# A change to a kernel

A Trainium2 kernel in raw Bass. Each change is traced through the code before it is run; then its result is given, and at the end why.

## The inputs

From the reference program:

~~~python
D_MODEL = 2048
BATCH = 1
SEQ = 256
DEPTH = 1
HEAD_DIM = 128
Q_BLOCK = 128
NEG = -1e30
FORCE = 1e9
EPS = 1e-6
MOBA_HEADS = 8
MOBA_BLOCK = 256
MOBA_TOPK = 3
MOBA_WIDTH = MOBA_HEADS * HEAD_DIM
NSA_HEADS = 8
NSA_KV_HEADS = 2
NSA_GROUP = NSA_HEADS // NSA_KV_HEADS
NSA_CMP_LEN = 32
NSA_CMP_STRIDE = 16
NSA_SLC_BLOCK = 64
NSA_TOPN = 8
NSA_WINDOW = 512
NSA_WIDTH = NSA_HEADS * HEAD_DIM
NSA_KV_WIDTH = NSA_KV_HEADS * HEAD_DIM
GLA_HEADS = 4
GLA_DK = 128
GLA_DV = 256
GLA_RANK = 16
GLA_TAU = 16.0
GLA_CHUNK = 64
GLA_KEY_WIDTH = GLA_HEADS * GLA_DK
GLA_WIDTH = GLA_HEADS * GLA_DV
N_BRANCH = 3
IN_SPLITS = (MOBA_WIDTH, MOBA_WIDTH, MOBA_WIDTH,
             NSA_WIDTH, 6 * NSA_KV_WIDTH, 3 * NSA_HEADS,
             GLA_KEY_WIDTH, GLA_KEY_WIDTH, GLA_WIDTH,
             GLA_RANK, GLA_WIDTH,
             N_BRANCH * D_MODEL)
IN_WIDTH = sum(IN_SPLITS)
MOE_GROUPS = 4
MOE_EXPERTS_PER_GROUP = 8
MOE_EXPERTS = MOE_GROUPS * MOE_EXPERTS_PER_GROUP
MOE_TOPK = 2
def setup_inputs(seed: int = 0) -> dict:
    key = jax.random.key(seed)
    ks = jax.random.split(key, 24)
    L = DEPTH
    def nrm(k, shape, scale):
        return jax.random.normal(k, shape, jnp.float32) * scale
    return {
        'x': nrm(ks[0], (BATCH, SEQ, D_MODEL), 1.0),
        'norm1_g': 1.0 + nrm(ks[1], (L, D_MODEL), 0.02),
        'w_in': nrm(ks[2], (L, D_MODEL, IN_WIDTH), D_MODEL ** -0.5),
        'nsa_cmp_pe': nrm(ks[3], (L, 2, NSA_CMP_LEN, HEAD_DIM), 0.1),
        'nsa_cmp_w1': nrm(ks[4], (L, 2, NSA_CMP_LEN * HEAD_DIM, HEAD_DIM), (NSA_CMP_LEN * HEAD_DIM) ** -0.5),
        'nsa_cmp_w2': nrm(ks[5], (L, 2, HEAD_DIM, HEAD_DIM), HEAD_DIM ** -0.5),
        'gla_wa': nrm(ks[6], (L, GLA_RANK, GLA_KEY_WIDTH), GLA_RANK ** -0.5),
        'gla_ba': nrm(ks[7], (L, GLA_KEY_WIDTH), 0.02),
        'gla_norm_g': 1.0 + nrm(ks[8], (L, GLA_DV), 0.02),
        'w_br_moba': nrm(ks[9], (L, MOBA_WIDTH, D_MODEL), MOBA_WIDTH ** -0.5),
        'w_br_nsa': nrm(ks[10], (L, NSA_WIDTH, D_MODEL), NSA_WIDTH ** -0.5),
        'w_br_gla': nrm(ks[11], (L, GLA_WIDTH, D_MODEL), GLA_WIDTH ** -0.5),
        'w_out': nrm(ks[12], (L, D_MODEL, D_MODEL), D_MODEL ** -0.5),
        'norm2_g': 1.0 + nrm(ks[13], (L, D_MODEL), 0.02),
        'router_group_w': nrm(ks[14], (L, D_MODEL, MOE_GROUPS), D_MODEL ** -0.5),
        'router_group_b': nrm(ks[15], (L, MOE_GROUPS), 0.01),
        'router_expert_w': nrm(ks[16], (L, D_MODEL, MOE_EXPERTS), D_MODEL ** -0.5),
        'router_expert_b': nrm(ks[17], (L, MOE_EXPERTS), 0.01),
        'expert_w_gate': nrm(ks[18], (L, MOE_EXPERTS, D_MODEL, MOE_FF), D_MODEL ** -0.5),
        'expert_w_up': nrm(ks[19], (L, MOE_EXPERTS, D_MODEL, MOE_FF), D_MODEL ** -0.5),
        'expert_w_down': nrm(ks[20], (L, MOE_EXPERTS, MOE_FF, D_MODEL), MOE_FF ** -0.5),
        'final_norm_g': 1.0 + nrm(ks[21], (D_MODEL,), 0.02),
    }
def setup_inputs(seed=0):
    import zlib
    import numpy as np
    out = dict(_drawn_inputs(seed))
    spreads = {}
    factors = {'gla_ba': 8.0,
     'gla_norm_g': 15.165,
     'router_group_b': 64.0,
     'router_expert_b': 24.459,
     'final_norm_g': 7.653,
     'nsa_cmp_pe': 5.072,
     'norm2_g': 3.544}
    for name, (base, spread) in spreads.items():
        noise = np.random.default_rng([zlib.crc32(name.encode()), seed]).standard_normal(out[name].shape)
        drawn = base * np.exp(spread * noise) if base else spread * noise
        out[name] = __import__('jax').numpy.asarray(drawn.astype(out[name].dtype))
    for name, factor in factors.items():
        out[name] = (out[name] * factor).astype(out[name].dtype)
    return out
~~~

## The kernel

This version passes the check below. Parts that the changes do not touch are left out, as marked.

~~~python
from contextlib import ExitStack
import concourse.bass as bass
from concourse import mybir
from concourse.alu_op_type import AluOpType as ALU
F32 = mybir.dt.float32
F32R = mybir.dt.float32r
I32 = mybir.dt.int32
ACT = mybir.ActivationFunctionType
AX_X = mybir.AxisListType.X
P = 128
T = 256
TT = T // P
D = 2048
KT = D // P
# ... lines 15 to 19 left out
CMP_LEN, CMP_STRIDE = 32, 16
NCMP = (T - CMP_LEN) // CMP_STRIDE + 1
# ... lines 22 to 25 left out
NE, GROUPS = 32, 4
EPG = NE // GROUPS
FF = 512
FT = FF // P
SLOTS = 64
NPAIR = NE // 2
W = 512
# ... lines 33 to 40 left out
UK, CW = 8, 256
USIZE = UK * CW
N_CG = D // CW
FM_COLS = ([C_GQ, C_GQ + CW, C_GK, C_GK + CW] + [C_MQ + CW * i for i in range(8)]
           + [C_NQ + CW * i for i in range(4)]
           + [C_NKV, C_NKV + CW, C_NKV + 2 * CW, C_NKV + 4 * CW])
TM_COLS = ([C_MV + CW * i for i in range(4)] + [C_GV + CW * i for i in range(4)]
# ... lines 48 to 51 left out
TM_KS, TM_VW, TM_GG = 8, 9, 10
CMP_AFTER = 10
N_CMPU = 4
U_TM = 2 * N_FM
U_MG = U_TM + 2 * N_TM
U_WO = U_MG + 9 * N_CG
U_END = U_WO + 2 * N_CG
# ... lines 59 to 61 left out
def load_of(u):
    return u + min(max(u - U_CMP, 0), N_CMPU)
# ... lines 64 to 88 left out
        for half in range(2):
# ... lines 90 to 123 left out
def build(nc, x, norm1_g, w_in, cmp_pe, cmp_w1, cmp_w2, gla_wa, gla_ba, gla_norm_g, w_br_moba, w_br_nsa,
          w_br_gla, w_out, norm2_g, rg_w, rg_b, re_w, re_b, e_gate, e_up, e_down, final_g, out):
    SCHED = schedule()
    with ExitStack() as ctx:
        def sb(name, shape, dt=F32):
            return ctx.enter_context(nc.sbuf_tensor(name, shape, dt))
        def sem(name):
            return ctx.enter_context(nc.semaphore(name))
# ... lines 132 to 140 left out
        ps = ctx.enter_context(nc.psum_tensor("ps", [P, 8, 512], F32))
# ... lines 142 to 148 left out
        def ar(a, n, parts=P):
            return at(AR0 + a, n, parts)
        def sm(a, n, parts=P):
            return at(SM0 + a, n, parts)
        ident = at(ID0, P)
        xs = at(XS0, TT * D).rearrange("p (a d) -> p a d", a=TT)
        h2 = at(HB0, TT * D).rearrange("p (a d) -> p a d", a=TT)
# ... lines 156 to 158 left out
        FM0 = RAW0 + 3 * USIZE
# ... lines 160 to 219 left out
        ss2, r2 = sm(5824, 4), sm(5828, 4)
        npass_f = sm(5832, 4)
# ... lines 222 to 224 left out
        gusb = sm(4096, 512)
        hmid = sm(4608, 256).rearrange("p (j s) -> p j s", j=FT)
        Sb = sm(4864, 256).rearrange("p (a s) -> p a s", a=TT)
        Gb = sm(5120, 256).rearrange("p (a s) -> p a s", a=TT)
        STb = sm(5376, 256)
# ... lines 230 to 236 stand in the diff
        rbb = sm(4928, 36)
        jm = sm(4964, NE)
        lg = sm(4996, 72).rearrange("p (a n) -> p a n", a=TT)
        em = sm(5068, 64).rearrange("p (a n) -> p a n", a=TT)
        oh1 = sm(5132, 64).rearrange("p (a n) -> p a n", a=TT)
        t64 = sm(5196, 64).rearrange("p (a n) -> p a n", a=TT)
        oh2 = sm(5260, 64).rearrange("p (a n) -> p a n", a=TT)
        goh = sm(5324, 8).rearrange("p (a n) -> p a n", a=TT)
        t8 = sm(5332, 8).rearrange("p (a n) -> p a n", a=TT)
        rs = sm(5340, 40).rearrange("p (i a) -> p i a", a=TT)
        M = sm(5380, 64).rearrange("p (a n) -> p a n", a=TT)
        UN = KT * W
# ... lines 249 to 255 stand in the diff
        s_ssx, s_ms, s_sq = sem("s_ssx"), sem("s_ms"), sem("s_sq")
        s_dve, s_act, s_pl, s_tmp = sem("s_dve"), sem("s_act"), sem("s_pl"), sem("s_tmp")
        s_xn, s_rowT, s_rowC = sem("s_xn"), sem("s_rowT"), sem("s_rowC")
        s_xT, s_hhi, s_hlo = sem("s_xT"), sem("s_hhi"), sem("s_hlo")
        s_wsh, s_wsl = sem("s_wsh"), sem("s_wsl")
        s_smp, s_sma, s_gaT, s_gaTc, s_z = sem("s_smp"), sem("s_sma"), sem("s_gaT"), sem("s_gaTc"), sem("s_z")
        s_y, s_e, s_ln = sem("s_y"), sem("s_e"), sem("s_ln")
        s_raw = [sem(f"s_raw{i}") for i in range(3)]
        s_hi, s_lo, s_use, s_cmpu = sem("s_hi"), sem("s_lo"), sem("s_use"), sem("s_cmpu")
        s_ev = sem("s_ev")
        s_gD, s_gE, s_gG, s_lv, s_gA = sem("s_gD"), sem("s_gE"), sem("s_gG"), sem("s_lv"), sem("s_gA")
        s_S, s_nb, s_exp, s_P, s_T, s_PT, s_V, s_O = (
            sem(n) for n in ("s_S", "s_nb", "s_exp", "s_P", "s_T", "s_PT", "s_V", "s_O"))
        s_flat, s_hid4, s_cmps, s_hid, s_cmp2, s_kvc = (
            sem(n) for n in ("s_flat", "s_hid4", "s_cmps", "s_hid", "s_cmp2", "s_kvc"))
        s_gpv, s_gsq, s_gcp, s_gms, s_grt, s_on, s_gtr, s_ogT = (
            sem(n) for n in ("s_gpv", "s_gsq", "s_gcp", "s_gms", "s_grt", "s_on", "s_gtr", "s_ogT"))
        s_ohi, s_olo = sem("s_ohi"), sem("s_olo")
        s_sig, s_mrg, s_mhi, s_mlo = sem("s_sig"), sem("s_mrg"), sem("s_mhi"), sem("s_mlo")
# ... lines 275 to 284 stand in the diff
            sem(n) for n in ("s_G", "s_Sm", "s_tr", "s_silu", "s_mid", "s_ST", "s_STc"))
        s_dn, s_osb, s_sc, s_add = sem("s_dn"), sem("s_osb"), sem("s_sc"), sem("s_add")
        s_gf, s_ssf, s_msf, s_sqf, s_y1, s_out = (
            sem(n) for n in ("s_gf", "s_ssf", "s_msf", "s_sqf", "s_y1", "s_out"))
        x_v = x.rearrange("b (a p) d -> (b a) p d", p=P)
        out_v = out.rearrange("b (a p) d -> (b a) p d", p=P)
        win_v = w_in[0].rearrange("(k p) n -> p k n", p=P)
        wout_v = w_out[0].rearrange("(k p) n -> p k n", p=P)
# ... lines 293 to 296 left out
        down_v = e_down.rearrange("a e (p j) n -> (a e) p j n", j=FT)
        def slot_of(u):
            return u % 3
        block = ctx.enter_context(nc.Block())
        @block.sync
        def _(sp):
            for t in range(TT):
                sp.dma_start(xs[:, t, :], x_v[t]).then_inc(s_x[t], 16)
# ... lines 305 to 309 left out
            def load_unit(slot, src):
                sp.dma_start(raw[:, slot], src).then_inc(s_raw[slot], 16)
            def win_unit(col, half):
                return win_v[:, UK * half:UK * half + UK, col]
            for u in range(U_CMP + 1):
                g, half = u // 2, u % 2
                col = (FM_COLS + TM_COLS)[g]
                if u >= 3:
                    sp.wait_ge(s_lo, u - 2)
                load_unit(u % 3, win_unit(slice(col, col + CW), half))
                if u == 2:
                    sp.dma_start(wa, gla_wa[0]).then_inc(s_const, 16)
                    sp.dma_start(w2, cmp_w2[0].rearrange("c d o -> d c o")).then_inc(s_const, 16)
                    sp.dma_start(gng, gla_norm_g[0].partition_broadcast(P)).then_inc(s_const, 16)
            for i in range(N_CMPU):
                p = U_CMP + 1 + 2 * i
                if i == 0:
                    sp.wait_ge(s_lo, U_CMP - 1)
                else:
                    sp.wait_ge(s_lo, U_CMP + i)
# ... lines 330 to 332 left out
                col = (FM_COLS + TM_COLS)[u // 2]
                if i == 0:
                    sp.wait_ge(s_lo, U_CMP)
# ... lines 336 to 338 left out
            for u in range(U_CMP + 1 + N_CMPU, U_MG):
                col = (FM_COLS + TM_COLS)[u // 2]
                if u == U_CMP + 2 + N_CMPU:
                    sp.wait_ge(s_cmpu, N_CMPU)
                else:
                    sp.wait_ge(s_lo, u - 2 if u > U_CMP + 2 + N_CMPU else u - 1)
                load_unit(load_of(u) % 3, win_unit(slice(col, col + CW), u % 2))
            for bi, branch in enumerate(BRANCH_ORDER):
                with sp.Fori(1, N_CG + 1) as m1:
                    for i in range(3):
                        sp.wait_ge(s_lo, m1 * 3 + (U_MG + 3 * N_CG * bi + i - 5))
                        if i < 2:
                            load_unit((U_MG + N_CMPU + i) % 3,
# ... lines 352 to 392 stand in the diff
                for q in range(2):
                    for h in range(2):
# ... lines 395 to 426 stand in the diff
            def link(ins):
                done[0] += 1
                ins.then_inc(s_pl, 1)
                pool.wait_ge(s_pl, done[0])
            link(nc.gpsimd.memset(ident, 0.0))
            nc.gpsimd.affine_select(out=ident, in_=ident, compare_op=ALU.not_equal, fill=1.0,
                                    base=0, pattern=[[-1, P]], channel_multiplier=1).then_inc(s_ident, 1)
# ... lines 434 to 438 left out
            for t in range(TT):
                for m, fill in ((cadd, NEG), (cmul, 0.0)):
                    nc.gpsimd.affine_select(out=m[:, t], in_=m[:, t], compare_op=ALU.is_ge, fill=fill,
                                            base=t * P - CMP_LEN + 1, pattern=[[-CMP_STRIDE, NCMP]],
# ... lines 443 to 453 left out
            pool.wait_ge(s_use, U_WO)
            nc.gpsimd.iota(jm, pattern=[[1, NE]], base=-64, channel_multiplier=0,
                           allow_small_or_imprecise_dtypes=True).then_inc(s_rc, 1)
            nc.gpsimd.iota(iota, pattern=[[1, SLOTS]], base=0,
                           channel_multiplier=0, allow_small_or_imprecise_dtypes=True).then_inc(s_rc, 1)
            nc.gpsimd.memset(ones, 1.0).then_inc(s_rc, 1)
            link(nc.gpsimd.memset(tri, 1.0))
            nc.gpsimd.affine_select(out=tri, in_=tri, compare_op=ALU.is_gt, fill=0.0, base=0,
                                    pattern=[[1, P]], channel_multiplier=-1).then_inc(s_rc, 1)
        N_MASKS = 1 + 2 * TT + LEVELS - 1
        @block.tensor
        def _(pe):
            mm = nc.tensor.matmul
# ... lines 467 to 480 left out
            pe.wait_ge(s_hlo, KT // 2)
# ... lines 482 to 489 left out
            def fm_unit(slot, bank, half, ah=None, al=None, whole=False):
# ... lines 491 to 500 left out
                return last.then_inc(s_use, 1)
            def tm_unit(slot, bank, half, ah, al):
                for t in range(TT):
                    for k in range(UK):
                        kk = UK * half + k
                        q = slice(t * P, t * P + P)
                        last = mm3(ps[:, bank, t * CW:t * CW + CW], ah[:, kk, q], al[:, kk, q],
                                   whi[:, slot, k], wlo[:, slot, k],
                                   t == 0 and k == 0 and half == 0, t == 1 and k == UK - 1 and half == 1)
                return last.then_inc(s_use, 1)
# ... lines 511 to 607 left out
            for step in SCHED:
# ... lines 609 to 631 left out
                elif step[0] == "tm":
                    _, g, half = step
                    G = N_FM + g
                    pe.wait_ge(s_lo, 2 * G + half + 1)
# ... lines 636 to 693 left out
            for bi in (1, 2):
                def gate_step(m, s):
                    pe.wait_ge(s_mrg, m - 1)
                    for part in range(3):
                        mg_unit(m * 3 + (U_MG + part), slot_of(U_MG + part), s, part, ohi[bi], olo[bi])
                pe.wait_ge(s_olo, bi + 1)
                with pe.Fori(bi * (N_CG // 2), (bi + 1) * (N_CG // 2)) as j:
                    for s in range(2):
                        gate_step(j * 2 + s, s)
            mh = merged_hi[:, :].rearrange("p (k t) -> p k t", k=KT)
# ... lines 704 to 739 stand in the diff
            mm(ps[:, 1, NE:2 * NE], ones, M[:, 0], start=True, stop=False)
# ... lines 741 to 746 stand in the diff
                for k in range(8 * half, 8 * half + 8):
                    o = ps[:, 2 + k // 4, (k % 4) * P:(k % 4 + 1) * P]
                    for t in range(TT):
                        last = mm(o, h2[:, t, :].rearrange("p (c k) -> p k c", k=KT)[:, k], Gb[:, t],
                                  start=t == 0, stop=t == TT - 1)
                last.then_inc(s_xg, 1)
            def scatter(m, t):
                if t == 0:
# ... lines 755 to 761 stand in the diff
                for h in range(2):
                    u = (2, 0)[par] + h
                    pe.wait_ge(s_u[u], uses * 32 + 32)
                    if h == 0 and par == 0:
# ... lines 766 to 768 left out
                    for j in range(8):
                        k = 8 * h + j
                        xk = xgT[:, k, par * SLOTS:par * SLOTS + SLOTS]
                        mm(ps[0:SLOTS, 0, :], xk, unit_g[u][:, j], start=k == 0, stop=k == KT - 1)
                        a = mm(ps[SLOTS:P, 0, :], xk, unit_u[u][:, j], start=k == 0, stop=k == KT - 1)
                    a.then_inc(s_gu0 if h == 0 else s_gu, 1)
            def turn_gate_up(n):
                pe.wait_ge(s_gus, n + 1)
                for j in range(FT):
# ... lines 778 to 791 stand in the diff
                n = m * 2
                gate_up(n, 0, uses, m)
                if not first:
                    scatter(m - 1, 0)
# ... lines 796 to 806 stand in the diff
                    gather(m + 1, 1)
                pe.wait_ge(s_Sm, m + 1)
                for t in range(TT):
# ... lines 810 to 820 stand in the diff
                with pe.Fori(1, NPAIR - 1) as i:
                    pair(base + i, q * NPAIR + i, False, False)
                pair(base + (NPAIR - 1), q * NPAIR + (NPAIR - 1), False, True)
                for t in range(TT):
                    scatter(base + (NPAIR - 1), t)
        @block.scalar
        def _(act):
            done = [0]
            def link(ins):
                done[0] += 1
                ins.then_inc(s_act, 1)
                act.wait_ge(s_act, done[0])
            A = nc.scalar.activation
            for t in range(TT):
                act.wait_ge(s_x[t], 16)
                A(ar(TM0 + 2048 * t, D), xs[:, t, :], ACT.Square, accum_out=ssx[:, t:t + 1]).then_inc(s_ssx, 1)
# ... lines 837 to 839 left out
            A(cols3, ps[:, 3, 0:84], ACT.Copy).then_inc(s_rowC, 1)
            act.wait_ge(s_rowC, 1)
            act.wait_ge(s_wsm, 32)
            A(wsm_hi, wsm, ACT.Copy).then_inc(s_wsh, 1)
# ... lines 844 to 848 left out
            def high_part(u, slot, rslot, uses):
                act.wait_ge(s_raw[rslot], uses * 16 + 16)
                if not (isinstance(u, int) and u < 3):
                    act.wait_ge(s_use, u - 2)
                A(whi[:, slot], raw[:, rslot], ACT.Copy).then_inc(s_hi, 1)
            def high_part_at(u):
                high_part(u, u % 3, load_of(u) % 3, load_of(u) // 3)
            def evac_fm(g, gi):
                act.wait_ge(s_use, g * 2 + 2)
                A(fm_flat[:, bass.ds(g * 512, 512)], ps[:, gi, :], ACT.Copy).then_inc(s_ev, 1)
# ... lines 859 to 862 left out
            A(smT, ps[0:40, 3, 0:T], ACT.Copy).then_inc(s_sma, 1)
# ... lines 864 to 874 left out
            for step in SCHED:
# ... lines 876 to 894 left out
                elif step[0] == "tm" and step[2] == 1:
# ... lines 896 to 898 left out
                    dst, c = ((mv, g) if g < 4 else (gv, g - 4) if g < 8 else (kv35, g - 8) if g < TM_GG
                              else (gg, g - TM_GG))
                    A(dst[:, :, c * CW:c * CW + CW], ps[:, G % 3, :].rearrange("p (a n) -> p a n", a=TT),
                      ACT.Silu if g >= TM_GG else ACT.Copy).then_inc(s_ev, 1)
                elif step[0] == "cmp1":
                    if step[1] == N_CMPU - 1:
                        act.wait_ge(s_cmpu, N_CMPU)
                        A(hid4, ps[:, 3, 0:2 * P], ACT.Copy).then_inc(s_hid4, 1)
# ... lines 907 to 910 left out
                elif step[0] == "cmp3":
                    act.wait_ge(s_cmp2, 1)
                    A(kcT, ps[:, 3, 0:30], ACT.Copy)
                    A(vc, ps[0:NCMP, 3, 64:64 + 2 * P].rearrange("p (g n) -> p g n", g=KVH), ACT.Copy).then_inc(s_kvc, 1)
                elif step[0] == "S":
# ... lines 916 to 919 left out
                    A(aP[u % 2][:, 0:P], ps[:, 6, 0:P], ACT.Exp, bias=b[:, 0:1], scale=SCALE,
                      accum_out=su[u % 2][:, 0:1])
                    last = A(aP[u % 2][:, P:3 * P], ps[:, 6, P:3 * P], ACT.Exp, bias=b[:, 1:2], scale=SCALE,
                             accum_out=su[u % 2][:, 1:2])
# ... lines 924 to 936 left out
                elif step[0] == "gpv":
# ... lines 938 to 942 left out
                    A(junk256, oraw[:, 2 * h + 1], ACT.Square, accum_out=ssg[:, 2 * h + 1:2 * h + 2]).then_inc(s_gsq, 1)
# ... lines 944 to 946 left out
                elif step[0] == "gtr":
                    h = step[1]
                    act.wait_ge(s_gtr, h + 1)
                    A(ogT[:, 2 * h:2 * h + 2].rearrange("p b t -> p (b t)"), ps[:, 5, :], ACT.Copy).then_inc(s_ogT, 1)
                elif step[0] == "osplit":
# ... lines 952 to 956 left out
                    if b == 2:
                        act.wait_ge(s_use, U_MG + 3 * N_CG)
                    A(ohi[b][:, :], osrc[b], ACT.Copy).then_inc(s_ohi, 1)
                elif step[0] == "mg" and step[2] == 2:
                    m = step[1]
                    act.wait_ge(s_use, U_MG + 3 * m + 3)
# ... lines 963 to 965 left out
            for bi in (1, 2):
                with act.Fori(bi * (N_CG // 2), (bi + 1) * (N_CG // 2)) as j:
                    for s in range(2):
                        m = j * 2 + s
                        for part in range(3):
                            i = 3 * s + part + 2
                            high_part(j * 6 + (U_MG + i), (U_MG + i) % 3, (U_MG + N_CMPU + i) % 3,
                                      j * 2 + (U_MG + N_CMPU + i) // 3)
                        act.wait_ge(s_use, m * 3 + (U_MG + 3))
                        act.wait_ge(s_mrg, m - 1)
                        A(sg[s], ps[:, 2 * s, :], ACT.Sigmoid).then_inc(s_sig, 1)
                        if bi == 2:
# ... lines 978 to 993 stand in the diff
            act.wait_ge(s_route, 1)
            npass = act.value_load(npass_i[0:1, 0:1], min_val=1, max_val=T // SLOTS)
            def copy_xg(m):
                act.wait_ge(s_xg, m * 2 + 1)
                A(xgT[:, 0:8].rearrange("p k s -> p (k s)"), ps[:, 2:4, :].rearrange("p a n -> p (a n)"),
                  ACT.Copy).then_inc(s_xgA, 1)
            def copy_gu(n):
                act.wait_ge(s_gu, n + 1)
                A(gusb, ps[:, 0, :], ACT.Copy).then_inc(s_gus, 1)
            def silu(n):
                act.wait_ge(s_tr, n + 1)
                tr = ps[:, 1, :].rearrange("p (j two s) -> p j two s", two=2, s=SLOTS)
                A(hmid, tr[:, :, 0], ACT.Silu).then_inc(s_silu, 1)
            def copy_out(n, par):
                act.wait_ge(s_dn, n + 1)
                o = osb[par * SLOTS:par * SLOTS + SLOTS]
                A(o[:, 0:1024], ps[0:SLOTS, 6:8, :].rearrange("p a n -> p (a n)"), ACT.Copy)
                A(o[:, 1024:D], ps[SLOTS:P, 6:8, :].rearrange("p a n -> p (a n)"), ACT.Copy).then_inc(s_osb, 1)
            def pair(m, last_of_pass):
# ... lines 1013 to 1021 left out
                A(STb, ps[:, 0, 0:T], ACT.Copy).then_inc(s_STc, 1)
                copy_out(n + 1, 1)
            with act.Fori(0, npass) as q:
                base = q * NPAIR
                copy_xg(base)
# ... lines 1027 to 1035 stand in the diff
        def _(dve):
            done = [0]
            v = nc.vector
            def link(ins):
# ... lines 1040 to 1050 stand in the diff
            dve.wait_ge(s_wsh, 1)
            v.tensor_tensor(wsm_lo, wsm, wsm_hi.bitcast(F32), ALU.subtract).then_inc(s_wsl, 1)
            dve.wait_ge(s_rowC, 1)
            for i in range(KT // 2):
                dve.wait_ge(s_hhi, i + 1)
# ... lines 1056 to 1060 left out
            def rest(u, slot, rslot):
                dve.wait_ge(s_hi, u + 1)
                v.tensor_tensor(wlo[:, slot], raw[:, rslot], whi[:, slot].bitcast(F32), ALU.subtract).then_inc(s_lo, 1)
# ... lines 1064 to 1081 left out
            def level_product(lv):
# ... lines 1083 to 1089 left out
                v.scalar_tensor_tensor(out=o1, in0=d1, scalar=SCALE, in1=halves(qflat, H)[1],
                                       op0=ALU.mult, op1=ALU.mult).then_inc(s_gG, 1)
            for step in SCHED:
# ... lines 1093 to 1151 left out
                elif step[0] == "S":
# ... lines 1153 to 1163 left out
                    v.tensor_scalar(b_[:, 0:n], m_[:, 0:n], -SCALE, 1e28, ALU.mult, ALU.min).then_inc(s_nb, 1)
# ... lines 1165 to 1194 left out
                elif step[0] == "gms":
                    dve.wait_ge(s_gsq, GH)
                    v.tensor_scalar(ssg, ssg, 1.0 / GDV, EPS, ALU.mult, ALU.add).then_inc(s_gms, 1)
# ... lines 1198 to 1216 left out
                elif step[0] == "mg" and step[2] == 2:
                    m = step[1]
                    dve.wait_ge(s_sig, m + 1)
                    v.tensor_tensor(merged_flat[:, 512 * m:512 * m + 512], sg[m % 2],
                                    ps[:, 2 * (m % 2) + 1, :], ALU.mult).then_inc(s_mrg, 1)
            for bi in (1, 2):
                with dve.Fori(bi * (N_CG // 2), (bi + 1) * (N_CG // 2)) as j:
                    for s in range(2):
# ... lines 1225 to 1229 left out
                        q = bass.ds(j * 1024 + (s * 512 - N_CG * bi * 512), 512)
                        v.tensor_tensor(sg[s], sg[s], ps[:, 2 * s + 1, :], ALU.mult).then_inc(s_tmp, 1)
                        dve.wait_ge(s_tmp, m - (N_CG - 1))
                        v.tensor_tensor(merged_flat[:, q], merged_flat[:, q], sg[s], ALU.add).then_inc(s_mrg, 1)
                        if bi == 2:
# ... lines 1235 to 1259 stand in the diff
                link(v.tensor_reduce(mxv, vals, AX_X, ALU.max))
                link(v.tensor_tensor(oh, vals, bc(mxv, n), ALU.is_equal))
                link(v.tensor_tensor(tmp, oh, jm[:, 0:n].unsqueeze(1).to_broadcast([P, TT, n]), ALU.mult))
                link(v.tensor_reduce(mnv, tmp, AX_X, ALU.min))
# ... lines 1264 to 1271 stand in the diff
            gx = [goh[:, t].unsqueeze(2).to_broadcast([P, GROUPS, EPG]) for t in range(TT)]
            for t in range(TT):
                ins = v.tensor_tensor(em[:, t].rearrange("p (g e) -> p g e", g=GROUPS),
                                      el[:, t].rearrange("p (g e) -> p g e", g=GROUPS), gx[t], ALU.mult)
            link(ins)
            link(v.tensor_scalar(oh1[:, :, 0:GROUPS], goh, -1.0, -NEG, ALU.add, ALU.mult))
# ... lines 1278 to 1298 left out
            link(v.tensor_scalar(t64, M, -1.0, 1e6, ALU.add, ALU.mult))
            link(v.tensor_tensor(posm, ps[:, 1, 0:2 * NE].rearrange("p (a e) -> p a e", a=TT), t64, ALU.add))
            link(v.tensor_reduce(rs[:, 10, 0:1], ps[:, 1, 2 * NE:3 * NE], AX_X, ALU.max))
            link(v.tensor_scalar(rs[:, 11, 0:1], rs[:, 10, 0:1], float(SLOTS), 1.0, ALU.is_gt, ALU.add))
            for k in range(2, T // SLOTS):
# ... lines 1304 to 1310 stand in the diff
            def make_g(e):
                for par in range(2):
                    for t in range(TT):
                        ins = v.tensor_scalar(Gb[:, t, par * SLOTS:par * SLOTS + SLOTS], iota,
                                              posm[:, t, bass.ds(e + par, 1)], None, ALU.is_equal)
# ... lines 1316 to 1327 left out
            def middle(n):
                dve.wait_ge(s_silu, n + 1)
                tr = ps[:, 1, :].rearrange("p (j two s) -> p j two s", two=2, s=SLOTS)
                v.tensor_tensor(hmid, hmid, tr[:, :, 1], ALU.mult).then_inc(s_mid, 1)
            def adds(m, t):
                for c in range(4):
                    dve.wait_ge(s_sc, m * 8 + (4 * t + c + 1))
                    xc = xs[:, t, c * W:c * W + W]
                    v.tensor_tensor(xc, xc, ps[:, 2 + c, :], ALU.add).then_inc(s_add, 1)
# ... lines 1337 to 1350 left out
            with dve.Fori(0, npass) as q:
                base = q * NPAIR
# ... lines 1353 to 1355 left out
                pair(base, 0, True, False)
                with dve.Fori(1, NPAIR - 1) as i:
                    pair(base + i, i * 2, False, False)
                pair(base + (NPAIR - 1), NE - 2, False, True)
                for t in range(TT):
# ... lines 1361 to 1371 stand in the diff
_OUTS = [((1, 256, 2048), 'float32')]
def kernel(**inputs):
    import numpy as _np
    import concourse.bacc as _bacc
# ... lines 1376 to 1389 left out
~~~

## The check

Each version is built for the chip and then run in the instruction-level simulator with its race detector on. The run must end, and the outputs must be finite and agree with the reference within bounds. A version can fail by a data race, a semaphore race, a deadlock, NaN or inf, wrong values, a read of memory that it has not written, or a refusal by the build. The simulator fills memory that was never written with NaN and refuses most reads of bytes that still belong to an earlier tile.

## Change 1, to the kernel above

~~~diff
--- before.py
+++ after.py
@@ -230,7 +230,8 @@
         iota = sm(5632, SLOTS)
         posm = sm(5696, 64).rearrange("p (a e) -> p a e", a=TT)
         wgt = sm(5760, 64).rearrange("p (a e) -> p a e", a=TT)
-        g2b = sm(0, D)
+        g2b = ar(FM0, D)
+        squares, ss2p = sm(5068, CW), sm(5456, TT * N_CG).rearrange("p (a g) -> p a g", a=TT)
         h2T = sm(0, KT * T).rearrange("p (k t) -> p k t", k=KT)
         rw = sm(4096, KT * 36).rearrange("p (k n) -> p k n", k=KT)
         tri, ones = sm(4672, P), sm(4800, P)
@@ -249,7 +250,9 @@
         unit_g = [ar(u * UN, UN // 2).rearrange("p (j f) -> p j f", j=8) for u in range(4)]
         unit_u = [ar(u * UN + UN // 2, UN // 2).rearrange("p (j f) -> p j f", j=8) for u in range(4)]
         wd = ar(4 * UN, UN).rearrange("p (j n) -> p j n", j=FT)
-        gfb = ar(0, D)
+        wd_last = ar(2 * UN, UN).rearrange("p (j n) -> p j n", j=FT)
+        gfb = ar(3 * UN, D)
+        ssfp = sm(0, TT * 4).rearrange("p (a c) -> p a c", a=TT)
         s_x = [sem(f"s_x{t}") for t in range(TT)]
         s_rows, s_wsm, s_const = sem("s_rows"), sem("s_wsm"), sem("s_const")
         s_ident, s_masks = sem("s_ident"), sem("s_masks")
@@ -275,10 +278,11 @@
         s_xr, s_x2 = sem("s_xr"), sem("s_x2")
         s_g2, s_rw = sem("s_g2"), sem("s_rw")
         s_ss2, s_ms2, s_sq2, s_h2 = sem("s_ss2"), sem("s_ms2"), sem("s_sq2"), sem("s_h2")
-        s_h2t, s_h2A, s_h2D, s_lgt, s_rc = sem("s_h2t"), sem("s_h2A"), sem("s_h2D"), sem("s_lgt"), sem("s_rc")
+        s_hg, s_ss2p, s_ssfp, s_r2 = sem("s_hg"), sem("s_ss2p"), sem("s_ssfp"), sem("s_r2")
+        s_h2t, s_h2A, s_lgt, s_rc = sem("s_h2t"), sem("s_h2A"), sem("s_lgt"), sem("s_rc")
         s_re, s_rex, s_M, s_pos, s_route = sem("s_re"), sem("s_rex"), sem("s_M"), sem("s_pos"), sem("s_route")
         s_u = [sem(f"s_u{u}") for u in range(4)]
-        s_wd = sem("s_wd")
+        s_wd = [sem(f"s_wd{par}") for par in range(2)]
         s_gu0, s_gu, s_gus, s_xg, s_xgA, s_xgD = (
             sem(n) for n in ("s_gu0", "s_gu", "s_gus", "s_xg", "s_xgA", "s_xgD"))
         s_G, s_Sm, s_tr, s_silu, s_mid, s_ST, s_STc = (
@@ -352,41 +356,44 @@
                                       win_unit(bass.ds(m1 * CW + (C_MG + branch * D - CW), CW), i))
                         else:
                             load_unit((U_MG + N_CMPU + i) % 3, br_v[branch][:, :, bass.ds(m1 * CW - CW, CW)])
-            def load_out(u, slot, col, half):
+            for i in range(2 * N_CG):
+                u = U_WO + i
                 sp.wait_ge(s_lo, u - 2)
-                load_unit(slot, wout_v[:, UK * half:UK * half + UK, col])
-            for i in range(6):
-                load_out(U_WO + i, (U_WO + N_CMPU + i) % 3, slice(i // 2 * CW, i // 2 * CW + CW), i % 2)
+                load_unit(load_of(u) % 3, wout_v[:, UK * (i % 2):UK * (i % 2) + UK, i // 2 * CW:i // 2 * CW + CW])
                 if i == 2:
                     sp.wait_ge(s_use, U_WO)
                     for t in range(TT):
                         sp.dma_start(xs[:, t, :], x_v[t]).then_inc(s_xr, 16)
-            with sp.Fori(1, 2) as j:
-                for i in range(6):
-                    load_out(j * 6 + (U_WO + i), (U_WO + N_CMPU + i) % 3,
-                             bass.ds(j * (3 * CW) + i // 2 * CW, CW), i % 2)
-            for i in range(12, 16):
-                load_out(U_WO + i, (U_WO + N_CMPU + i) % 3, slice(i // 2 * CW, i // 2 * CW + CW), i % 2)
-            sp.dma_start(g2b, norm2_g[0].partition_broadcast(P)).then_inc(s_g2, 16)
-            sp.dma_start(rw[:, :, 0:GROUPS], rg_w[0].rearrange("(k p) n -> p k n", p=P)).then_inc(s_rw, 16)
-            sp.dma_start(rw[:, :, GROUPS:36], re_w[0].rearrange("(k p) n -> p k n", p=P)).then_inc(s_rw, 16)
-            sp.dma_start(rbb[:, 0:GROUPS], rg_b[0].partition_broadcast(P)).then_inc(s_rw, 16)
-            sp.dma_start(rbb[:, GROUPS:36], re_b[0].partition_broadcast(P)).then_inc(s_rw, 16)
-            def load_gu(u, e, h):
+                if i == 3:
+                    sp.dma_start(g2b, norm2_g[0].partition_broadcast(P)).then_inc(s_g2, 16)
+                if i == 4:
+                    sp.dma_start(rw[:, :, 0:GROUPS], rg_w[0].rearrange("(k p) n -> p k n", p=P)).then_inc(s_rw, 16)
+                    sp.dma_start(rw[:, :, GROUPS:36], re_w[0].rearrange("(k p) n -> p k n", p=P)).then_inc(s_rw, 16)
+                    sp.dma_start(rbb[:, 0:GROUPS], rg_b[0].partition_broadcast(P)).then_inc(s_rw, 16)
+                    sp.dma_start(rbb[:, GROUPS:36], re_b[0].partition_broadcast(P)).then_inc(s_rw, 16)
+            def load_gate(u, e, h):
                 sp.dma_start(unit_g[u], gate_v[bass.ds(e, 1), :, 8 * h:8 * h + 8].rearrange(
                     "e p j f -> (e p) j f")).then_inc(s_u[u], 16)
+            def load_up(u, e, h):
                 sp.dma_start(unit_u[u], up_v[bass.ds(e, 1), :, 8 * h:8 * h + 8].rearrange(
                     "e p j f -> (e p) j f")).then_inc(s_u[u], 16)
-            def load_down(e):
+            def load_gu(u, e, h):
+                load_gate(u, e, h)
+                load_up(u, e, h)
+            def load_down(e, par, to):
                 for h in range(2):
-                    sp.dma_start(wd[:, 2 * h:2 * h + 2], down_v[bass.ds(e, 1), :, 2 * h:2 * h + 2].rearrange(
-                        "e p j n -> (e p) j n")).then_inc(s_wd, 16)
-            load_down(0)
+                    sp.dma_start(to[:, 2 * h:2 * h + 2], down_v[bass.ds(e, 1), :, 2 * h:2 * h + 2].rearrange(
+                        "e p j n -> (e p) j n")).then_inc(s_wd[par], 16)
+            load_down(0, 0, wd)
+            load_up(2, 0, 0)
+            sp.wait_ge(s_lo, U_END)
+            load_up(1, 1, 1)
             sp.wait_ge(s_use, U_END)
-            for h in range(2):
-                load_gu(2 + h, 0, h)
-            for h in range(2):
-                load_gu(h, 1, h)
+            load_gu(3, 0, 1)
+            sp.wait_ge(s_hg, N_CG)
+            load_gate(2, 0, 0)
+            load_gu(0, 1, 0)
+            load_gate(1, 1, 1)
             sp.wait_ge(s_route, 1)
             npass = sp.value_load(npass_i[0:1, 0:1], min_val=1, max_val=T // SLOTS)
             def rest_of(n, e0):
@@ -395,32 +402,35 @@
                         sp.wait_ge(s_gu0 if h == 0 else s_gu, n + q + 1)
                         load_gu((2, 0)[q] + h, e0 + 2 + q, h)
                     sp.wait_ge(s_dn, n + q + 1)
-                    load_down(e0 + 1 + q)
+                    load_down(e0 + 1 + q, 1 - q, wd)
             with sp.Fori(0, NE // 2 - 1) as i:
                 rest_of(2 * i, 2 * i)
-            sp.wait_ge(s_dn, NE - 1)
-            load_down(NE - 1)
+            sp.wait_ge(s_gu, NE - 1)
+            load_down(NE - 1, 1, wd_last)
             with sp.If(npass > 1):
                 with sp.Fori(1, npass) as q:
                     base = q * NE
-                    for h in range(2):
-                        sp.wait_ge(s_gu0 if h == 0 else s_gu, base - 1)
-                        load_gu(2 + h, 0, h)
-                    sp.wait_ge(s_dn, base)
-                    load_down(0)
+                    sp.wait_ge(s_gu, base - 1)
+                    load_gu(3, 0, 1)
+                    sp.wait_ge(s_dn, base - 1)
+                    load_down(0, 0, wd)
                     for h in range(2):
                         sp.wait_ge(s_gu, base)
                         load_gu(h, 1, h)
+                    sp.wait_ge(s_dn, base)
+                    load_gu(2, 0, 0)
                     with sp.Fori(0, NE // 2 - 1) as i:
                         rest_of(base + 2 * i, 2 * i)
-                    sp.wait_ge(s_dn, base + NE - 1)
-                    load_down(NE - 1)
+                    sp.wait_ge(s_gu, base + (NE - 1))
+                    load_down(NE - 1, 1, wd_last)
             sp.wait_ge(s_gu, npass * NE)
             sp.dma_start(gfb, final_g.partition_broadcast(P)).then_inc(s_gf, 16)
             for t in range(TT):
-                sp.wait_ge(s_y1, t + 1)
-                sp.dma_start(out_v[t], h2[:, t, :]).then_inc(s_out, 16)
-            sp.wait_ge(s_out, 16 * TT)
+                for h in range(2):
+                    sp.wait_ge(s_y1, 2 * t + h + 1)
+                    sp.dma_start(out_v[t][:, h * (D // 2):(h + 1) * (D // 2)],
+                                 h2[:, t, h * (D // 2):(h + 1) * (D // 2)]).then_inc(s_out, 16)
+            sp.wait_ge(s_out, 32 * TT)
         @block.gpsimd
         def _(pool):
             done = [0]
@@ -704,36 +714,38 @@
             ml = merged_lo[:, :].rearrange("p (k t) -> p k t", k=KT)
             pe.wait_ge(s_mlo, N_CG)
             pe.wait_ge(s_mrg, 3 * N_CG)
-            def out_group(g, gi):
-                for half in range(2):
-                    pe.wait_ge(s_lo, g * 2 + (U_WO + half + 1))
-                    if half == 0 and not (isinstance(g, int) and g < 3):
-                        pe.wait_ge(s_x2, g - 2)
-                    tm_unit(slot_of(U_WO + 2 * gi + half), gi, half, mh, ml)
-            for g in range(3):
-                out_group(g, g)
-            with pe.Fori(1, 2) as j:
-                for gi in range(3):
-                    out_group(j * 3 + gi, gi)
-            for g in (6, 7):
-                out_group(g, g - 6)
-            pe.wait_ge(s_h2, TT)
-            for i in range(KT // 2):
-                if i >= 4:
-                    pe.wait_ge(s_h2A if i % 2 else s_h2D, (i - 4) // 2 + 1)
-                for k in (2 * i, 2 * i + 1):
+            def turn_x2(g):
+                pe.wait_ge(s_hg, g + 1)
+                if g >= 2:
+                    pe.wait_ge(s_h2A, g - 1)
+                for k in (2 * g, 2 * g + 1):
                     for t in range(TT):
-                        last = nc.tensor.transpose(ps[:, 4 + i % 4, (k % 2) * T + t * P:(k % 2) * T + t * P + P],
+                        last = nc.tensor.transpose(ps[:, 4 + g % 2, (k % 2) * T + t * P:(k % 2) * T + t * P + P],
                                                    h2[:, t, k * P:k * P + P], ident)
                 last.then_inc(s_h2t, 1)
-            pe.wait_ge(s_h2A, KT // 4)
-            pe.wait_ge(s_h2D, KT // 4)
-            pe.wait_ge(s_rw, 64)
-            for t in range(TT):
-                for k in range(KT):
-                    last = mm(ps[:, 0, 64 * t:64 * t + 36], h2T[:, k, t * P:t * P + P], rw[:, k, :],
-                              start=k == 0, stop=k == KT - 1)
-            last.then_inc(s_lgt, 1)
+            def logits(g):
+                if g == 0:
+                    pe.wait_ge(s_rw, 64)
+                pe.wait_ge(s_h2A, g + 1)
+                for t in range(TT):
+                    for k in (2 * g, 2 * g + 1):
+                        last = mm(ps[:, 6 + t, 0:36], h2T[:, k, t * P:t * P + P], rw[:, k, :],
+                                  start=k == 0, stop=k == KT - 1)
+                if g == N_CG - 1:
+                    last.then_inc(s_lgt, 1)
+            for g in range(N_CG):
+                for half in range(2):
+                    pe.wait_ge(s_lo, U_WO + 2 * g + half + 1)
+                    if half == 0 and g >= 3:
+                        pe.wait_ge(s_x2, g - 2)
+                    tm_unit(slot_of(U_WO + 2 * g + half), g % 3, half, mh, ml)
+                    if half == 0 and g >= 1:
+                        turn_x2(g - 1)
+                    if half == 0 and g >= 2:
+                        logits(g - 2)
+            logits(N_CG - 2)
+            turn_x2(N_CG - 1)
+            logits(N_CG - 1)
             pe.wait_ge(s_rc, 4)
             pe.wait_ge(s_M, 1)
             mm(ps[:, 1, 0:NE], tri, M[:, 0], start=True, stop=True)
@@ -741,6 +753,7 @@
             mm(ps[:, 1, NE:2 * NE], tri, M[:, 1], start=False, stop=True)
             mm(ps[:, 1, 2 * NE:3 * NE], ones, M[:, 0], start=True, stop=False)
             mm(ps[:, 1, 2 * NE:3 * NE], ones, M[:, 1], start=False, stop=True).then_inc(s_pos, 1)
+            pe.wait_ge(s_h2, TT)
             pe.wait_ge(s_route, 1)
             npass = pe.value_load(npass_i[0:1, 0:1], min_val=1, max_val=T // SLOTS)
             def gather(m, half):
@@ -755,7 +768,7 @@
                     pe.wait_ge(s_osb, m * 2 + 2)
                 for c in range(4):
                     if t == 1:
-                        pe.wait_ge(s_add, m * 8 + (c + 2))
+                        pe.wait_ge(s_add, m * 8 + (c + 9))
                     mm(ps[:, 2 + c, :], STb[:, t * P:t * P + P], osb[:, c * W:c * W + W],
                        start=True, stop=True).then_inc(s_sc, 1)
             def gate_up(n, par, uses, m):
@@ -778,14 +791,14 @@
                     a = nc.tensor.transpose(ps[:, 1, j * P:j * P + P],
                                             gusb.rearrange("p (c j) -> p j c", j=FT)[:, j], ident)
                 a.then_inc(s_tr, 1)
-            def down(n):
+            def down(n, m, par, w):
                 pe.wait_ge(s_mid, n + 1)
-                pe.wait_ge(s_wd, n * 32 + 32)
+                pe.wait_ge(s_wd[par], m * 32 + 32)
                 for c in range(2):
                     for j in range(FT):
-                        mm(ps[0:SLOTS, 6 + c, :], hmid[:, j], wd[:, j, c * W:c * W + W],
+                        mm(ps[0:SLOTS, 6 + c, :], hmid[:, j], w[:, j, c * W:c * W + W],
                            start=j == 0, stop=j == FT - 1)
-                        a = mm(ps[SLOTS:P, 6 + c, :], hmid[:, j], wd[:, j, 1024 + c * W:1024 + c * W + W],
+                        a = mm(ps[SLOTS:P, 6 + c, :], hmid[:, j], w[:, j, 1024 + c * W:1024 + c * W + W],
                                start=j == 0, stop=j == FT - 1)
                 a.then_inc(s_dn, 1)
             def pair(m, uses, first, last_of_pass):
@@ -796,11 +809,11 @@
                 turn_gate_up(n)
                 if not first:
                     scatter(m - 1, 1)
-                down(n)
+                down(n, m, 0, wd)
                 gate_up(n + 1, 1, uses, m)
                 if not last_of_pass:
                     pe.wait_ge(s_G, m + 2)
-                    pe.wait_ge(s_add, m * 8 + 1)
+                    pe.wait_ge(s_add, m * 8 + 8)
                     gather(m + 1, 0)
                 turn_gate_up(n + 1)
                 if not last_of_pass:
@@ -810,11 +823,11 @@
                     a = nc.tensor.transpose(ps[:, 0, t * P:t * P + P], Sb[:, t], ident)
                 a.then_inc(s_ST, 1)
                 pe.wait_ge(s_osb, n + 1)
-                down(n + 1)
+                down(n + 1, m, 1, wd_last if last_of_pass else wd)
             with pe.Fori(0, npass) as q:
                 base = q * NPAIR
                 pe.wait_ge(s_G, base + 1)
-                pe.wait_ge(s_add, q * (8 * NPAIR) + 1)
+                pe.wait_ge(s_add, q * (8 * NPAIR) + 8)
                 for half in range(2):
                     gather(base, half)
                 pair(base, q * NPAIR, True, False)
@@ -978,16 +991,33 @@
                             act.wait_ge(s_mrg, m + 1)
                             q = bass.ds(j * 1024 + (s * 512 - N_CG * 2 * 512), 512)
                             A(merged_hi[:, q], merged_flat[:, q], ACT.Copy).then_inc(s_mhi, 1)
-            for u in range(U_WO, U_END - 2):
-                high_part_at(u + 2)
-            act.wait_ge(s_x2, N_CG)
-            for t in range(TT):
-                A(h2[:, t, :], xs[:, t, :], ACT.Square, accum_out=ss2[:, t:t + 1]).then_inc(s_ss2, 1)
+            def square_group(g):
+                act.wait_ge(s_x2, g + 1)
+                for t in range(TT):
+                    if g + t >= 1:
+                        act.wait_ge(s_ss2p, 2 * g + t)
+                    A(squares, xs[:, t, g * CW:g * CW + CW], ACT.Square, accum_out=ss2p[:, t, g:g + 1]
+                      ).then_inc(s_ss2p, 1)
+            def copy_h2T(g):
+                act.wait_ge(s_h2t, g + 1)
+                A(h2T[:, 2 * g:2 * g + 2, :].rearrange("p k t -> p (k t)"), ps[:, 4 + g % 2, :], ACT.Copy
+                  ).then_inc(s_h2A, 1)
+            for g in range(N_CG):
+                if g < N_CG - 1:
+                    high_part_at(U_WO + 2 * g + 2)
+                if g >= 1:
+                    square_group(g - 1)
+                if g < N_CG - 1:
+                    high_part_at(U_WO + 2 * g + 3)
+                if g >= 1:
+                    copy_h2T(g - 1)
+            square_group(N_CG - 1)
             act.wait_ge(s_ms2, 1)
             A(r2[:, 0:TT], ss2[:, 2:4], ACT.Sqrt).then_inc(s_sq2, 1)
-            for i in range(1, KT // 2, 2):
-                act.wait_ge(s_h2t, i + 1)
-                A(h2T[:, 2 * i:2 * i + 2, :].rearrange("p k t -> p (k t)"), ps[:, 4 + i % 4, :], ACT.Copy).then_inc(s_h2A, 1)
+            copy_h2T(N_CG - 1)
+            act.wait_ge(s_r2, 1)
+            for t in range(TT):
+                nc.scalar.mul(h2[:, t, :], h2[:, t, :], r2[:, 2 + t:3 + t]).then_inc(s_h2, 1)
             act.wait_ge(s_re, 1)
             A(t8, t8, ACT.Exp)
             A(rs[:, 5], rs[:, 5], ACT.Exp).then_inc(s_rex, 1)
@@ -1027,9 +1057,11 @@
                 with act.Fori(0, NPAIR - 1) as i:
                     pair(base + i, False)
                 pair(base + (NPAIR - 1), True)
-            act.wait_ge(s_add, npass * (8 * NPAIR) + 1)
             for t in range(TT):
-                A(h2[:, t, :], xs[:, t, :], ACT.Square, accum_out=ss2[:, t:t + 1]).then_inc(s_ssf, 1)
+                for c in range(4):
+                    act.wait_ge(s_add, npass * (8 * NPAIR) + (4 * t + c + 1))
+                    q = slice(c * W, c * W + W)
+                    A(h2[:, t, q], xs[:, t, q], ACT.Square, accum_out=ssfp[:, t, c:c + 1]).then_inc(s_ssfp, 1)
             act.wait_ge(s_msf, 1)
             A(r2[:, 0:TT], ss2[:, 2:4], ACT.Sqrt).then_inc(s_sqf, 1)
         @block.vector
@@ -1040,11 +1072,16 @@
                 done[0] += 1
                 ins.then_inc(s_dve, 1)
                 dve.wait_ge(s_dve, done[0])
-            def rms_scale(ss, r, width, s_in, s_out, s_root, n):
-                dve.wait_ge(s_in, n)
+            def rms_scale(ss, r, width, s_in, s_out, s_root, n, inputs=None, s_ready=None):
+                dve.wait_ge(s_in, inputs or n)
                 v.tensor_scalar(ss[:, n:2 * n], ss[:, 0:n], 1.0 / width, EPS, ALU.mult, ALU.add).then_inc(s_out, 1)
                 dve.wait_ge(s_root, 1)
-                link(v.reciprocal(r[:, n:2 * n], r[:, 0:n]))
+                ins = v.reciprocal(r[:, n:2 * n], r[:, 0:n])
+                if s_ready is None:
+                    link(ins)
+                else:
+                    ins.then_inc(s_ready, 1)
+                    dve.wait_ge(s_ready, 1)
             rms_scale(ssx, rx, D, s_ssx, s_ms, s_sq, TT)
             for t in range(TT):
                 v.tensor_scalar(xn[:, t, :], xs[:, t, :], rx[:, 2 + t:3 + t], None, ALU.mult).then_inc(s_xn, 1)
@@ -1235,25 +1272,26 @@
                             dve.wait_ge(s_mhi, m - (2 * N_CG - 1))
                             v.tensor_tensor(merged_lo[:, q], merged_flat[:, q], merged_hi[:, q].bitcast(F32),
                                             ALU.subtract).then_inc(s_mlo, 1)
-            def add_out(g, gi):
-                dve.wait_ge(s_use, g * 2 + (U_WO + 2))
-                dst = xs[:, :, bass.ds(g * CW, CW)]
-                v.tensor_tensor(dst, dst, ps[:, gi, :].rearrange("p (a n) -> p a n", a=TT), ALU.add).then_inc(s_x2, 1)
+            def add_out(g):
+                dve.wait_ge(s_use, U_WO + 2 * g + 2)
+                q = slice(g * CW, g * CW + CW)
+                v.tensor_tensor(xs[:, :, q], xs[:, :, q], ps[:, g % 3, :].rearrange("p (a n) -> p a n", a=TT), ALU.add
+                                ).then_inc(s_x2, 1)
+                if g == 0:
+                    dve.wait_ge(s_g2, 16)
+                dve.wait_ge(s_x2, g + 1)
+                v.tensor_tensor(h2[:, :, q], xs[:, :, q], g2b[:, q].unsqueeze(1).to_broadcast([P, TT, CW]), ALU.mult
+                                ).then_inc(s_hg, 1)
             for g in range(N_CG):
                 for half in range(2):
                     if 2 * g + half + 2 < 2 * N_CG:
                         rest_at(U_WO + 2 * g + half + 2)
                 if g == 0:
                     dve.wait_ge(s_xr, 16 * TT)
-                add_out(g, g % 3)
-            rms_scale(ss2, r2, D, s_ss2, s_ms2, s_sq2, TT)
-            dve.wait_ge(s_g2, 16)
-            for t in range(TT):
-                v.scalar_tensor_tensor(out=h2[:, t, :], in0=xs[:, t, :], scalar=r2[:, 2 + t:3 + t], in1=g2b,
-                                       op0=ALU.mult, op1=ALU.mult).then_inc(s_h2, 1)
-            for i in range(0, KT // 2, 2):
-                dve.wait_ge(s_h2t, i + 1)
-                v.tensor_copy(h2T[:, 2 * i:2 * i + 2, :].rearrange("p k t -> p (k t)"), ps[:, 4 + i % 4, :]).then_inc(s_h2D, 1)
+                add_out(g)
+            dve.wait_ge(s_ss2p, TT * N_CG)
+            v.tensor_reduce(ss2[:, 0:TT], ss2p, AX_X, ALU.add).then_inc(s_ss2, 1)
+            rms_scale(ss2, r2, D, s_ss2, s_ms2, s_sq2, TT, 1, s_r2)
             def bc(ap, n):
                 return ap.unsqueeze(2).to_broadcast([P, TT, n])
             def first_max(vals, mxv, mnv, tmp, oh, n):
@@ -1264,8 +1302,10 @@
                 link(v.tensor_tensor(oh, tmp, bc(mnv, n), ALU.is_equal))
             dve.wait_ge(s_lgt, 1)
             dve.wait_ge(s_rc, 4)
-            lgp = ps[:, 0, 0:128].rearrange("p (a n) -> p a n", a=TT)[:, :, 0:36]
-            link(v.tensor_tensor(lg, lgp, rbb.unsqueeze(1).to_broadcast([P, TT, 36]), ALU.add))
+            for t in range(TT):
+                ins = v.scalar_tensor_tensor(out=lg[:, t], in0=ps[:, 6 + t, 0:36], scalar=r2[:, 2 + t:3 + t], in1=rbb,
+                                             op0=ALU.mult, op1=ALU.add)
+            link(ins)
             gl, el = lg[:, :, 0:GROUPS], lg[:, :, GROUPS:36]
             first_max(gl, rs[:, 0], rs[:, 1], t8, goh, GROUPS)
             link(v.tensor_tensor(t8, gl, bc(rs[:, 0], GROUPS), ALU.subtract))
@@ -1304,7 +1344,7 @@
                 link(v.tensor_scalar(rs[:, 12, 0:1], rs[:, 10, 0:1], float(SLOTS * k), None, ALU.is_gt))
                 link(v.tensor_tensor(rs[:, 11, 0:1], rs[:, 11, 0:1], rs[:, 12, 0:1], ALU.add))
             v.tensor_copy(npass_i, rs[:, 11, 0:1]).then_inc(s_route, 1)
-            v.memset(npass_f[:, 1:2], 0.0).then_inc(s_add, 1)
+            v.memset(npass_f[:, 1:2], 0.0).then_inc(s_add, 8)
             v.memset(npass_f[:, 2:3], 0.0).then_inc(s_STc, 1)
             dve.wait_ge(s_route, 1)
             npass = dve.value_load(npass_i[0:1, 0:1], min_val=1, max_val=T // SLOTS)
@@ -1361,11 +1401,15 @@
                     adds(base + (NPAIR - 1), t)
                 v.tensor_scalar(posm, posm, -float(SLOTS), None, ALU.add).then_inc(s_M, 1)
                 dve.wait_ge(s_M, q + 2)
-            rms_scale(ss2, r2, D, s_ssf, s_msf, s_sqf, TT)
+            dve.wait_ge(s_ssfp, TT * 4)
+            v.tensor_reduce(ss2[:, 0:TT], ssfp, AX_X, ALU.add).then_inc(s_ssf, 1)
+            rms_scale(ss2, r2, D, s_ssf, s_msf, s_sqf, TT, 1)
             dve.wait_ge(s_gf, 16)
             for t in range(TT):
-                v.scalar_tensor_tensor(out=h2[:, t, :], in0=xs[:, t, :], scalar=r2[:, 2 + t:3 + t], in1=gfb,
-                                       op0=ALU.mult, op1=ALU.mult).then_inc(s_y1, 1)
+                for h in range(2):
+                    q = slice(h * (D // 2), (h + 1) * (D // 2))
+                    v.scalar_tensor_tensor(out=h2[:, t, q], in0=xs[:, t, q], scalar=r2[:, 2 + t:3 + t], in1=gfb[:, q],
+                                           op0=ALU.mult, op1=ALU.mult).then_inc(s_y1, 1)
 _INS = ['x', 'norm1_g', 'w_in', 'nsa_cmp_pe', 'nsa_cmp_w1', 'nsa_cmp_w2', 'gla_wa', 'gla_ba', 'gla_norm_g',
         'w_br_moba', 'w_br_nsa', 'w_br_gla', 'w_out', 'norm2_g', 'router_group_w', 'router_group_b',
         'router_expert_w', 'router_expert_b', 'expert_w_gate', 'expert_w_up', 'expert_w_down', 'final_norm_g']
~~~

### Trace

1. The hunks in order.
- Views: `g2b` moves from `sm(0, D)` to `ar(FM0, D)`. `squares` is at sm 5068..5324 and `ss2p` at sm 5456..5472.
- `wd_last` is ar 16384..24576 (unit 2), `gfb` moves to ar 24576 (unit 3), `ssfp` is sm 0..8.
- Semaphores: `s_hg`, `s_ss2p`, `s_ssfp`, `s_r2` come in, `s_h2D` goes, `s_wd` becomes two.
- SP: output loads unrolled, norm and router loads earlier, unit loads split, last down weights into `wd_last`, output in halves.
- PE: transposes and logits interleaved with the output projection, in banks 4, 5 and 6, 7. The `s_add` constants grow by 7. `down` takes `par` and `w`.
- ACT: square sums per group, all `h2T` copies, the scaling of `h2`; final squares in chunks.
- DVE: `h2` = xs times `g2b` per group, reductions, logits scaled by `r2`, preset of `s_add` to 8.

2. Early SP loads. Does `g2b` arrive over live bytes? It is issued at i=3, after `sp.wait_ge(s_use, U_WO)` at i=2, so PE has finished every merge matmul. DVE's last merge adds may still run. Whether `sg` or `merged_flat` lies at FM0 is in lines left out. The views show `FM0 = RAW0 + 3 * USIZE`, the feature area that the projections fill. `rw` and `rbb` follow at i=4 behind the same wait; Pool writes its neighbours `tri` and `ones` behind the same condition.

3. Unit loads. With whi, wlo and raw of 6144 each from ar 0, RAW0 would be 12288 and FM0 18432; the offsets are not printed. On that layout:
- `load_up(1, 1, 1)` fills 12288..16384, raw only, after `s_lo >= U_END`. Each `rest` follows the ACT copy of the same raw slot, so both readers are finished.
- `load_up(2, 0, 0)` fills 20480..24576, just above `g2b`, which ends at 20480.
- `load_gate(2, 0, 0)` covers 16384..20480 and waits for `s_hg >= N_CG`, after the last `g2b` read.
- Units 0, 3 and the gate half of 1 wait for `s_use >= U_END`.
The waits fit that layout exactly. Each of units 1 and 2 collects 16+16 before `uses * 32 + 32` passes.

4. Does `h2` at HB0 get written too early? The first write is now in `add_out(0)`, after `s_use >= U_WO+2`. PE still reads `mh` and `ml`. These cannot share the hi/lo input buffer while merge gates need it, as `merged_hi` is filled during those gates; the exact place of HB0's other views is not printed.

5. Deadlock in the projection, g=0: ACT does high parts U_WO+2 and, after `s_use >= U_WO+1`, U_WO+3. DVE does both rests, then waits for `s_use >= U_WO+2`, which PE meets with units already split, and signals `s_x2`=1, `s_hg`=1.

6. Middle, g=3. PE: half 0 waits `s_x2 >= 1`; `turn_x2(2)` waits `s_hg >= 3` and `s_h2A >= 1`; `logits(1)` waits `s_h2A >= 2`, given by ACT in its iteration 2 after `s_h2t >= 2`, which PE signalled in its own iteration 2. ACT's iteration 3 waits `s_x2 >= 3` and then `s_use >= U_WO+7`, that is half 0 of group 3, already issued before the turn. PE's half 1 needs `s_lo >= U_WO+8`, rest of unit U_WO+7, which is DVE's iteration 2. No cycle.

7. Last, g=7. PE ends with `logits(6)` (`s_h2A >= 7`, ACT iteration 7), `turn_x2(7)` (`s_hg >= 8`), `logits(7)` (`s_h2A >= 8`). ACT does `square_group(7)`, so `s_ss2p`=16; DVE reduces, signals `s_ss2`=1 and `s_ms2`; ACT takes the root and only then `copy_h2T(7)`. DVE needs only `s_sq2`. `inputs=1` matches the single increment of `s_ss2`.

8. PSUM. Output groups use banks 0..2, transposes 4 and 5, logits 6 and 7. Do the two logit groups clear each other? The Trainium skill's PSUM page says a `first_mm` clears bits over its whole bank; `ps[:, 6 + t, 0:36]` gives each t its own bank, so both stay intact through the 8 visits. Bank 4 is rewritten by `turn_x2(g)` only after `s_h2A >= g-1`, the copy of g-2. DVE reads 6 and 7 after `s_lgt`; rank matmuls in bank 1 come after `s_M`, past `add_out(7)`.

9. `h2` in place. ACT multiplies by `r2[:, 2+t]` after `s_r2 >= 1`, and after `copy_h2T(7)`, which waits `s_h2t >= 8`; every transpose read is over. PE gathers behind `s_h2 >= TT`. Logits use unscaled values, then `scalar=r2[:, 2 + t:3 + t]` and `rbb`: r factors out of the sum, so values agree. One PSUM tensor input only, and `rbb` reaches DVE through PE's `s_rw` wait and `s_lgt`.

10. `squares` is guarded by `act.wait_ge(s_ss2p, 2 * g + t)`, the exact number before that write. It overlaps `em`..`oh2`, written after `s_ss2p >= 16`; `ss2p` lies above M (ends 5444).

11. `s_add` counts. Preset 8. Scatter t=1 of pair m, chunk c: 8+8m+c+1 = `m * 8 + (c + 9)`. Gather of m+1 needs pairs 0..m-1: 8+8m. Final: the add (t, c) of the last pair leaves 128·npass+4t+c+1, just what ACT waits for. So each final square reads a finished chunk.

12. `ssfp` at sm 0..8 is written while later scatter matmuls may still read `osb`. Whether `osb` starts at sm 0 is in lines left out. A `xgT` there would be dead, since the last `gate_up` precedes the scatters.

13. Down weights. e0+1 is odd, `1 - q` = 1 for q=0, and e0+2 takes 0: 16 loads of each parity a pass, so `m * 32 + 32` holds. Expert 31 goes into unit 2 after `s_gu >= 31`, when expert 30 has finished units 2 and 3. Experts 30 and 31 can be in flight together, but on separate semaphores. In a second pass `wd` reloads after `s_dn >= base-1` and unit 2 after `s_dn >= base`, when `wd_last` has been read. PE's last waits need only loads already issued.

14. Tail. `gfb` covers unit 3 after all `s_gu`. DVE writes `h2` after `s_ssfp >= 8`; output halves wait 1..4, and 4×16 = `32 * TT`. `nc.scalar.mul` with a [P,1] operand is the multiply of an ACTIVATE, whose scale may be a per-partition operand.

15. Every count and bank that is printed closes. The remaining risk is unseen placement: `g2b` at FM0 early and `ssfp` at sm 0. The riskiest access is `load_gate(2, 0, 0)` over `g2b`, closed by `sp.wait_ge(s_hg, N_CG)`. The forecast is a pass.

Verdict before the run: it passes the check (chance of passing: 82 in 100).

### Result

The version passed the check.

## Why change 1 passed

A near version failed with a semaphore race:

~~~text
SemaphoreRace: PE (I-7175) waits for semaphore $196 s_wd >= 992, which can be met by SP (I-539) (incremented it to 976), SP (I-540) (incremented it to 992) and also by SP (I-544) (incremented it to 1008), SP (I-545) (incremented it to 1024): on hardware the wait may pass after either.
~~~

From that version to this one (the hunks that bear on the fault; 3 others are left out):

~~~diff
--- before.py
+++ after.py
@@ -283,5 +283,5 @@
         s_re, s_rex, s_M, s_pos, s_route = sem("s_re"), sem("s_rex"), sem("s_M"), sem("s_pos"), sem("s_route")
         s_u = [sem(f"s_u{u}") for u in range(4)]
-        s_wd = sem("s_wd")
+        s_wd = [sem(f"s_wd{par}") for par in range(2)]
         s_gu0, s_gu, s_gus, s_xg, s_xgA, s_xgD = (
             sem(n) for n in ("s_gu0", "s_gu", "s_gus", "s_xg", "s_xgA", "s_xgD"))
@@ -381,9 +381,9 @@
                 load_gate(u, e, h)
                 load_up(u, e, h)
-            def load_down(e, to):
+            def load_down(e, par, to):
                 for h in range(2):
                     sp.dma_start(to[:, 2 * h:2 * h + 2], down_v[bass.ds(e, 1), :, 2 * h:2 * h + 2].rearrange(
-                        "e p j n -> (e p) j n")).then_inc(s_wd, 16)
-            load_down(0, wd)
+                        "e p j n -> (e p) j n")).then_inc(s_wd[par], 16)
+            load_down(0, 0, wd)
             load_up(2, 0, 0)
             sp.wait_ge(s_lo, U_END)
@@ -403,9 +403,9 @@
                         load_gu((2, 0)[q] + h, e0 + 2 + q, h)
                     sp.wait_ge(s_dn, n + q + 1)
-                    load_down(e0 + 1 + q, wd)
+                    load_down(e0 + 1 + q, 1 - q, wd)
             with sp.Fori(0, NE // 2 - 1) as i:
                 rest_of(2 * i, 2 * i)
             sp.wait_ge(s_gu, NE - 1)
-            load_down(NE - 1, wd_last)
+            load_down(NE - 1, 1, wd_last)
             with sp.If(npass > 1):
                 with sp.Fori(1, npass) as q:
@@ -792,7 +792,7 @@
                                             gusb.rearrange("p (c j) -> p j c", j=FT)[:, j], ident)
                 a.then_inc(s_tr, 1)
-            def down(n, w):
+            def down(n, m, par, w):
                 pe.wait_ge(s_mid, n + 1)
-                pe.wait_ge(s_wd, n * 32 + 32)
+                pe.wait_ge(s_wd[par], m * 32 + 32)
                 for c in range(2):
                     for j in range(FT):
@@ -824,5 +824,5 @@
                 a.then_inc(s_ST, 1)
                 pe.wait_ge(s_osb, n + 1)
-                down(n + 1, wd_last if last_of_pass else wd)
+                down(n + 1, m, 1, wd_last if last_of_pass else wd)
             with pe.Fori(0, npass) as q:
                 base = q * NPAIR
~~~

The easiest place to break is the early load of the last expert's down weights. `load_down(NE - 1, 1, wd_last)` has only `sp.wait_ge(s_gu, NE - 1)` between it and expert 30's load, so expert 31's load can be in flight while expert 30's is still landing. What keeps it right is `s_wd = [sem(f"s_wd{par}") for par in range(2)]` with `.then_inc(s_wd[par], 16)`: expert 30 counts on parity 0 and expert 31 on parity 1, and PE waits for `s_wd[par]` at `m * 32 + 32`.

Two loads of one parity do not overlap. Expert 30's load waits for `s_dn` at 30, so expert 29's weights have been used before expert 31's load is issued. In a later pass, `sp.wait_ge(s_dn, base - 1)` puts expert 0's load behind the previous expert 30.

The near version kept one `s_wd`. Expert 30's two halves raise it to 976 and 992, expert 31's to 1008 and 1024, and PE waits for 30·32+32 = 992. The message says that either pair can meet that wait. The rule comes from the message; the Trainium skill's DMA page warns likewise that two DMAs in flight on one semaphore can satisfy a wait early.

On a chip. No chip run of this version is shown, and a pass in the simulator leaves that open.

The trace in hindsight. Step 13 decided it: "Experts 30 and 31 can be in flight together, but on separate semaphores" is exactly what the near version lacked. It did not show that loads of one parity stay apart; the `s_dn` waits that precede the loads in SP's order close that (expert 31's own wait is on `s_gu`, behind the `s_dn` wait of expert 30's load). Steps 3 and 4 rested on unprinted offsets, and step 12 on the unprinted place of `osb`; the pass in the simulator shows no fault there on that run, while the layout itself stays unseen.

To carry over. When a change issues a DMA earlier, so that it can overlap an earlier DMA counted on the same semaphore, check whether the later increments can meet the earlier wait; with two alternating semaphores, also check that two loads of one parity never overlap.
